# A change to a kernel

A Trainium2 kernel in raw Bass. Each change is traced through the code before it is run; then its result is given, and at the end why.

## The inputs

From the reference program:

~~~python
D_MODEL = 1024
BATCH = 1
SEQ = 512
DEPTH = 1
HEAD_DIM = 64
DIFF_HEADS = 4
DIFF_V_DIM = 2 * HEAD_DIM
DSA_HEADS = 4
DSA_LATENT = 128
DSA_V_DIM = 64
IDX_HEADS = 8
IDX_DIM = 32
DSA_TOPK_MAX = 256
MOBA_HEADS = 4
MOBA_BLOCK = 256
MOBA_TOPK_MAX = 3
N_BUCKETS = 32
MAX_DISTANCE = 128
N_BIAS_HEADS = DIFF_HEADS + DSA_HEADS + MOBA_HEADS
D_FF = 4 * D_MODEL
Q_BLOCK = 128
MOBA_Q_CHUNK = 32
EPS = 1e-6
A_Q = DIFF_HEADS * 2 * HEAD_DIM
A_K = DIFF_HEADS * 2 * HEAD_DIM
A_V = DIFF_HEADS * DIFF_V_DIM
B_Q = DSA_HEADS * DSA_LATENT
B_KV = DSA_LATENT
B_IQ = IDX_HEADS * IDX_DIM
B_IK = IDX_DIM
B_IW = IDX_HEADS
C_QKV = MOBA_HEADS * HEAD_DIM
G_COLS = 3 * D_MODEL
SPLIT_SIZES = (A_Q, A_K, A_V, B_Q, B_KV, B_IQ, B_IK, B_IW, C_QKV, C_QKV, C_QKV, G_COLS)
IN_COLS = A_Q + A_K + A_V + B_Q + B_KV + B_IQ + B_IK + B_IW + 3 * C_QKV + G_COLS
DEPTH_2 = 2
DEEPNORM_ALPHA = (2 * DEPTH_2) ** 0.25
DEEPNORM_BETA = (8 * DEPTH_2) ** -0.25
LN_EPS = 1e-5
CONV_CH = D_MODEL
def setup_inputs(seed=0):
    out = dict(first_inputs(seed))
    for name, value in second_inputs(seed + 1).items():
        if name != "x":
            out[name + "_2"] = value
    return out
def setup_inputs(seed=0):
    import zlib
    import numpy as np
    out = dict(_drawn_inputs(seed))
    spreads = {}
    factors = {'norm_mix': 4.771,
     'gate_b': 8.0,
     'diff_subln': 7.499,
     'dsa_kv_norm': 8.0,
     'norm_mlp': 3.163,
     'even_conv_b_2': 8.0,
     'even_conv_ln_g_2': 8.0,
     'even_conv_ln_b_2': 8.0,
     'even_ssm_conv_b_2': 8.0,
     'even_d_skip_2': 8.0,
     'even_ssm_norm_g_2': 8.0,
     'odd_head_norm_g_2': 8.0}
    for name, (base, spread) in spreads.items():
        noise = np.random.default_rng([zlib.crc32(name.encode()), seed]).standard_normal(out[name].shape)
        drawn = base * np.exp(spread * noise) if base else spread * noise
        out[name] = __import__('jax').numpy.asarray(drawn.astype(out[name].dtype))
    for name, factor in factors.items():
        out[name] = (out[name] * factor).astype(out[name].dtype)
    return out
~~~

## The kernel

This version passes the check below. Parts that the changes do not touch are left out, as marked.

~~~python
import math
from contextlib import ExitStack
import numpy as np
import concourse.bass as bass
from concourse import mybir
F32 = mybir.dt.float32
F32R = mybir.dt.float32r
ALU = mybir.AluOpType
ACT = mybir.ActivationFunctionType
AX = mybir.AxisListType
P = 128
D = 1024
# ... lines 13 to 16 left out
TAKEN = -3.0e38
HEADS = 4
DH = 64
IDX_HEADS = 8
IDX_DIM = 32
BUCKETS = 32
TOPK = min(256, S // 4)
FF = 4 * D
FC = FF // P
LAM_INIT = 0.8 - 0.6 * math.exp(0.0)
COL_AQ, COL_AK, COL_AV, COL_BQ = 0, 512, 1024, 1536
COL_BKV = 2048
COL_IQ = COL_BKV + 128
COL_IK = COL_IQ + 256
COL_IW = COL_IK + 32
COL_CQ = COL_IW + 8
COL_CK = COL_CQ + 256
COL_CV = COL_CK + 256
COL_G = COL_CV + 256
ALPHA = 4 ** 0.25
CONV_W = 31
SSM_CONV = 4
SSM_HEADS = 16
XBC = D + 2 * 2 * 128
XBC_C = XBC // P
EV_VAL, EV_GATE, EV_Z, EV_XBC, EV_DT = 0, D, 2 * D, 3 * D, 3 * D + XBC
GLA_HEADS = 4
GLA_C = 64
OD_Q, OD_K, OD_V, OD_G, OD_LOW = 0, 512, 1024, 2048, 3072
GLA_RANK = 16
MEM = 256
WC = 128
# ... lines 49 to 55 stand in the diff
TAIL = LEAD = 3
Q_PLACES = {1: (2, 5, 8, 10), 2: (1, 3, 5, 8, 10)}
OUT_ORDER = [(t + j, half) for t in (0, 2) for half in range(2) for j in range(2)]
O_LEAD = 8192
MOD_ROWS = (2, 3)
ADA_PLACES = tuple(4864 + 1024 * j for j in range(7)) + tuple(14848 + 1024 * j for j in range(6))
ADA_LATE = 40
STEPS = range(16)
XBC_ORDER = (0, 1, 2, 3, 8, 10, 4, 5, 6, 7, 9, 11)
XBC_FIRST = 10
def t5_bucket(n):
    n = np.maximum(n, 0)
    nf = np.maximum(n, 1).astype(np.float32)
    half = BUCKETS // 2
    large = half + (np.log(nf / np.float32(half)) / np.float32(math.log(128 / half)) * np.float32(half)).astype(np.int32)
    return np.where(n < half, n, np.minimum(large, BUCKETS - 1))
def shape_constants():
    i = np.arange(P)
    ident = np.eye(P, dtype=np.float32)
    upper = (i[:, None] <= i[None, :]).astype(np.float32)
    seg_mask = np.where(i[:, None] <= i[None, :], 0.0, NEG).astype(np.float32)
    again = np.tile((np.arange(S) % GLA_C != 0).astype(np.float32), (P, 1))
    causal = np.zeros((P, S), np.float32)
    causal[:, S - P:] = np.where(i[:, None] >= i[None, :], 0.0, NEG)
    square = np.concatenate([ident, upper, seg_mask, again, causal, ident[::-1]], axis=1)
    width = 640
    dist = (S - 1) - np.arange(width)
    onehot = np.zeros((BUCKETS + 1, width), np.float32)
    bucket = t5_bucket(dist)
    for m in range(width):
        onehot[bucket[m], m] = 1.0
    onehot[BUCKETS] = np.where(dist < 0, NEG, 0.0)
# ... lines 88 to 90 left out
        self.sem, self.name, self.known = sem, name, known
        self.count, self.marks = 0, {}
    def up(self, *mark, by=1):
        self.count += by
        if mark:
            self.marks[mark] = self.count
        return by
# ... lines 98 to 102 left out
    def wait_ge(self, progress, *mark):
        value = mark[0] if isinstance(mark[0], int) else progress.at(*mark)
        if value > self.seen.get(progress.name, 0):
            self.seen[progress.name] = value
            self.e.wait_ge(progress.sem, value)
class Ring:
    def __init__(self, name, bufs, rings, after=None):
        self.bufs, self.after, self.known = bufs, after, rings.known and rings.known[name]
        self.place, self.freed, self.n = {}, {}, 0
        self.holds, self.out, self.before = [None] * len(bufs), set(), {}
# ... lines 113 to 131 left out
        self.before[key] = progress.name, count
# ... lines 133 to 158 left out
class Unit:
    def __init__(self, name, m, dram, x="X", tokens=S, split=True, first=True, final=True, pair=False, out=None,
# ... lines 161 to 164 left out
        self.kc, self.cols = dram[0].shape[0] // P, sum(d.shape[1] for d in dram)
        self.n = self.raw = self.raw_before = self.high = self.high_before = self.room = None
        self.low = "dve"
# ... lines 168 to 170 left out
def columns_of(name, w, c0, cols, x, tokens=S, lead=False):
    return [Unit(name, m, [w[:, c0 + m * P:c0 + (m + 1) * P]], x, tokens, pair=lead and m == 0) for m in range(cols // P)]
def in_parts(name, parts, groups):
    return [Unit(name, m, [w[:, m * P:(m + 1) * P]], x, first=p == 0, final=p == len(parts) - 1, out=(name, m),
                 apart=group == groups[-1])
            for group in groups for p, (w, x) in enumerate(parts) for m in group]
def plan(A):
# ... lines 178 to 215 left out
    for j, name in enumerate(("b second", "b fill", "b third")):
# ... lines 217 to 229 left out
    def mlp(stage, w1, w2, x):
        plans[stage, "ff1"] = after_norm((stage, "ff1"), columns_of(("ff1", stage), w1, 0, FF, x))
        if stage == 0:
            for j, u in enumerate(ada[ADA_LATE:]):
# ... lines 234 to 246 left out
    plans["ev xbc"], plans["ev xbc end"] = units[:XBC_FIRST], units[XBC_FIRST:]
# ... lines 248 to 259 left out
    for n, u in enumerate(yout):
# ... lines 261 to 291 left out
    plans["gla low"] = [Unit("low", 0, [odd[:, OD_LOW:OD_LOW + GLA_RANK]], "X7")]
# ... lines 293 to 307 left out
    for name, us in plans.items():
        if name[-1] == "lead":
            first = every.index(us[0])
            for j, u in enumerate(us):
                u.high, u.room = HIGH_SLOTS + j, every[first - TAIL - 1]
            us[-1].raw = RAW_SLOTS
    for j, u in enumerate(plans["mod"][:len(ADA_PLACES)]):
        u.raw = RAW_SLOTS + 1 + j
    raw_users, high_users, raws, highs = {}, {}, 0, 0
    for n, u in enumerate(every):
# ... lines 318 to 320 left out
        if u.split and u.high is None:
            u.high, highs = highs % HIGH_SLOTS, highs + 1
        u.raw_before, raw_users[u.raw] = raw_users.get(u.raw), u
        if u.split:
            u.high_before, high_users[u.high] = high_users.get(u.high), u
    by_name = {(u.name, u.m): u for u in every}
    for u in every[by_name["cv", 0].n:by_name["gate", KC].n] + every[by_name["evv", 1].n:by_name["yout", KC - 1].n + 1]:
        u.low = "pool"
    plans["y lead"][1].low = plans["y lead"][2].low = "dve"
    plans["project parts"] = [project[:2]] + [[u] for u in project[2:]]
    return plans, every, by_name
def program(nc, A, out, schedule):
    ctx = ExitStack()
    with ctx:
# ... lines 335 to 342 left out
        low_by = {"dve": dve, "pool": pool}
# ... lines 344 to 364 left out
        high_slots += [area_of(arena_r, O_LEAD + j * KC * WC) for j in range(LEAD)]
        raw_slots.append([area_of(a, O_LEAD + LEAD * KC * WC) for a in (arena, arena_r)])
        raw_slots += [[area_of(a, o) for a in (arena, arena_r)] for o in ADA_PLACES]
        const = sb("const", [P, 4 * P + 2 * S])
        ones = sb("ones", [P, P])
        vec = sb("vec", [P, 6, P])
        stat = sb("stat", [P, 3, S])
        sq = sb("sq", [P, 2, S])
        eps_t = sb("eps", [P, 4])
        lamb = sb("lamb", [P, 3 * P])
        modc = sb("modc", [P, 7 * KC])
        soft = sb("soft", [P, 64])
        gates = sb("gates", [P, 2, S])
        gbh = sb("gbh", [P, 24])
        ident = const[:, 0:P]
        upper = const[:, P:2 * P]
        seg_mask = const[:, 2 * P:3 * P]
        again = const[:, 3 * P:3 * P + S]
        causal = const[:, 3 * P + S:3 * P + 2 * S]
        flip = const[:, 3 * P + 2 * S:4 * P + 2 * S]
        banks = [ctx.enter_context(nc.psum_tensor(f"ps{i}", [P, 512], F32)) for i in range(8)]
        def area(off, *shape, r=False):
            n = int(np.prod(shape))
            assert off + n <= ARENA, (off, shape)
            v = (arena_r if r else arena)[:, off:off + n]
            if len(shape) == 2:
                v = v.rearrange("p (a b) -> p a b", a=shape[0])
            if len(shape) == 3:
                v = v.rearrange("p (a b c) -> p a b c", a=shape[0], b=shape[1])
            return v, off + n
        def chunks(a, kc, cols):
            return a[:, 0:kc * cols].rearrange("p (k c) -> p k c", k=kc)
        def flat(u, r):
# ... lines 398 to 403 stand in the diff
        att_out = Ring("att_out", banks[7:8], rings)
        att4 = Ring("att4", banks[4:8], rings)
        sq_rings = {}
        before = None
        EVEN_SQ = ("conv", "g0", "g1")
        for st in ("mix", "n0", "r0", "r1", "conv", "g0", "g1") + tuple((i, j) for i in (1, 2) for j in range(3)):
            if st not in EVEN_SQ[1:]:
                before = Ring(f"sq {st}", [sq[:, 0, :], sq[:, 1, :]], rings, after=before)
            sq_rings[st] = before
        gate_ring = Ring("gates", [gates[:, j, :] for j in range(2)], rings)
        ada_late_ring = Ring("ada late", [gates[:, j, 0:2 * P].rearrange("p (a b) -> p a b", a=2) for j in range(2)], rings)
        st_ring = Ring("soft", [soft[:, 4 * j:4 * j + 4] for j in range(8)], rings)
        xin, o1 = area(0, NT, D)
        packs, _ = area(o1, 6, P)
        pack_lists = [
            [("norm_mix", 8), ("gate_b", 24), ("norm_mlp", 8), ("norm_final", 8), ("diff_subln", 1),
             ("dsa_kv_norm", 1), ("ada_b", 48), ("c", 8)],
            [("even_conv_b_2", 8), ("even_conv_ln_g_2", 8), ("even_conv_ln_b_2", 8),
             ("even_ssm_conv_b_2", 12), ("even_ssm_norm_g_2", 8), ("even_ssm_conv_w_2", 48),
             ("odd_b_gate_2", 4), ("odd_head_norm_g_2", 2)],
            [("ln_g_2", 48), ("ln_b_2", 48)],
        ]
        col = {}
        for n, names in enumerate(pack_lists):
            at = 0
            for name, rows in names:
                col[name] = (n, at, rows)
                at += rows
        conv_rows = A["even_conv_w_2"][0].rearrange("t (m p) -> (t m) p", p=P)
        def pack_rows(name):
            a = A[name]
            while len(a.shape) > 1:
# ... lines 436 to 566 left out
        low, o = area(o, S)
# ... lines 568 to 586 left out
        def half_place(u, half):
            if u.apart:
                return lin if half == 0 or u.m == KC - 1 else att4, (*u.out, half), slice(0, HALF)
# ... lines 590 to 620 left out
        tap_slots |= {("xbc", m): 1 for m in XBC_ORDER[8:XBC_FIRST]} | {("xbc end",): 6}
        tap_slots |= {("scan", st): 3 if st < 14 else 2 if st == 14 else 0 for st in STEPS}
        out_items = plans["y lead"] + plans["y out"]
        tap_slots |= {("y out", i): 0 if isinstance(u, Step) else (4 if i < 12 else 3) if u.name != "yout" else 2 if i < 3 else 5
                      for i, u in enumerate(out_items)}
# ... lines 626 to 647 left out
        def sync_program(e):
# ... lines 649 to 656 left out
            for u in units:
# ... lines 658 to 668 left out
                for d in u.dram:
                    dst = chunks(raw_slots[u.raw][0], u.kc, u.cols)[:, :, c:c + d.shape[1]]
# ... lines 671 to 679 left out
        def tensor_program(e):
# ... lines 681 to 689 left out
                    for j in range(u.tokens // P):
                        if u.name == "iw":
                            last = e.matmul(b[:, j * 8:(j + 1) * 8], g[0:8, j * P:(j + 1) * P], ident[0:8, 0:8],
                                            start=True, stop=True)
                        elif u.name == "dt":
                            last = e.transpose(b[:, j * 16:(j + 1) * 16], g[0:16, j * P:(j + 1) * P], ident[0:16, 0:16])
                        else:
                            last = e.transpose(b[:, j * P:(j + 1) * P], g[:, j * P:(j + 1) * P], ident)
                    last.then_inc(pe.sem, pe.up("turn", u.name, u.m))
                    gate_ring.free(pe, "turn", u.name, u.m)
            def bank_of(u):
                if not u.first:
                    return lin.of(*u.out)
                b, freed = lin.take(*u.out)
                w.wait_ge(*freed)
                return b
            def half_bank(u, half):
                ring, key, cols = half_place(u, half)
                if not u.first or half and not u.apart:
                    return ring.of(*key)[:, cols]
                b, freed = ring.take(*key)
                w.wait_ge(*freed)
                return b[:, cols]
            def tail_products(u, half):
                b, hs = half_bank(u, half), HALVES[half]
                hi, lo = chunks(high_flat(u), u.kc, u.cols), chunks(flat(u, 1), u.kc, u.cols)
                if half and not u.apart:
                    w.wait_ge(dve, "h", stage_of(u), u.m, 0)
                for k in range(u.kc):
                    xh, xl = chunk_of(u, k)
                    w.wait_ge(act, "high", u.n)
                    w.wait_ge(act, "xh", u.x, k)
# ... lines 722 to 728 stand in the diff
                hs = HALVES[half]
                outs = [(lin.of(*u.out) if half else bank_of(u))[:, hs] for u in us]
                for k in range(KC):
                    for u, b in zip(us, outs):
                        hi, lo = chunks(high_flat(u), u.kc, u.cols), chunks(flat(u, 1), u.kc, u.cols)
                        xh, _ = chunk_of(u, k)
# ... lines 735 to 741 stand in the diff
                lows = [(k, u, b) for k in range(KC) for u, b in zip(us, outs)]
                if us[0].room is None:
                    lows.sort(key=lambda v: v[1].n)
                for k, u, b in lows:
                    hi = chunks(high_flat(u), u.kc, u.cols)
                    _, xl = chunk_of(u, k)
                    w.wait_ge(dve, "xl", u.x, k, half)
                    last = e.matmul(b, hi[:, k, :], xl[:, hs], start=False, stop=k == KC - 1)
                    if half and k == KC - 1:
                        last.then_inc(pe.sem, pe.up("unit", u.n))
            def half_sums(st, half):
                hs = HALVES[half]
                if st in BLOCK_NORMS:
                    b, freed = att4.take("m", st, half)
                    w.wait_ge(*freed)
                    w.wait_ge(pool, "sums", st, KC - 2, half)
                    e.matmul(b[:, 0:HALF], ones[:, :], acc_s[:, hs], start=True, stop=False)
                    w.wait_ge(dve, "h", st, KC - 1, half)
                    e.matmul(b[:, 0:HALF], ones[:, :], hT[:, KC - 1, hs], start=False, stop=True).then_inc(
                        pe.sem, pe.up("m", st, half))
                b, freed = att4.take("q", st, half)
                w.wait_ge(*freed)
                w.wait_ge(dve, "sumq", st, KC - 2, half)
                e.matmul(b[:, 0:HALF], ones[:, :], acc_q[:, hs], start=True, stop=False)
                w.wait_ge(act, "sq", st, KC - 1, half)
                e.matmul(b[:, 0:HALF], ones[:, :], sq_rings[st].of(st, KC - 1, half)[:, hs], start=False, stop=True).then_inc(
                    pe.sem, pe.up("q", st, half))
                sq_rings[st].free(pe, st, KC - 1, half)
            def half_norm(st, tail, lead=None):
                for u in tail:
                    tail_products(u, 0)
                tail_products(tail[0], 1)
                half_sums(st, 0)
                for u in tail[1:]:
                    tail_products(u, 1)
                if lead:
                    lead_products(lead, 0, lambda: half_sums(st, 1), 2)
                    lead_products(lead, 1)
                else:
                    half_sums(st, 1)
            def products(us, part=None, ks=None):
                if ks is None:
                    ks = range(us[0].kc) if part is None else range(part * KC // 2, (part + 1) * KC // 2)
                outs = [(lin.of(*u.out) if ks[0] else bank_of(u))[0:u.cols, 0:u.tokens] for u in us]
                for k in ks:
                    for u, b in zip(us, outs):
                        hi, lo = chunks(high_flat(u), u.kc, u.cols), chunks(flat(u, 1), u.kc, u.cols)
                        xh, xl = chunk_of(u, k)
                        w.wait_ge(act, "high", u.n)
                        w.wait_ge(act, "xh", u.x, k)
# ... lines 792 to 798 stand in the diff
            def ada_total(m):
                b, freed = att_now[0].take("ada", m)
                w.wait_ge(*freed)
                w.wait_ge(dve, "ada sum", m)
                two_parts(b[:, 0:1], m)
            def two_parts(b, m):
                a = ada_place(m).of(m)
                e.matmul(b, a[:, 0, :], ones[:, 0:1], start=True, stop=False)
                e.matmul(b, a[:, 1, :], ones[:, 0:1], start=False, stop=True).then_inc(pe.sem, pe.up("ada", m))
                ada_place(m).free(pe, m)
            def mod_rows(b, i):
                k = MOD_ROWS[i]
                for h in range(2):
                    u = mods[2 * k + h]
                    w.wait_ge(d_raw[u.raw], "unit", u.n)
                    w.wait_ge(dve, "cond")
                    for j in range(KC):
                        at = i * 16 + h * KC + j
                        last = e.matmul(b[:, at:at + 1], flat(u, 0)[:, j * P:(j + 1) * P], cond[:, k, :], start=True, stop=True)
                last.then_inc(pe.sem, pe.up("mod rows", i))
            def memory_turn(li, k):
                b, freed = att_now[0].take("mem", li, k)
                w.wait_ge(*freed)
                w.wait_ge(d_mem[li], "mem")
                for kk in range(2):
                    for t in range(2):
                        last = e.transpose(b[:, kk * MEM + t * P:kk * MEM + (t + 1) * P],
                                           mem[:, t, (k + kk) * P:(k + kk + 1) * P], ident)
                last.then_inc(pe.sem, pe.up("mem", li, k))
            def run(stage):
                run_units(plans[stage])
            def run_units(steps):
# ... lines 831 to 914 left out
            for i, part in enumerate(plans["project parts"]):
# ... lines 916 to 945 left out
            for i in range(17):
                if i < 16:
                    h, qt = tiles[i]
                    for m in range(2):
                        rows = slice(DH * m, DH * (m + 1))
# ... lines 951 to 1004 left out
            def row_scores(name, h, qt):
                if name == "c":
                    rows = slice(DH * (h % 2), DH * (h % 2 + 1))
# ... lines 1008 to 1014 left out
            def moba_fill(i):
                for u in plans["moba", i]:
                    products([u], ks=range(0 if u.name == "branch" else KC // 2, u.kc))
# ... lines 1018 to 1021 left out
            def dsa_fill(j):
                for u in dsa_units[j]:
                    products([u], ks=range(0 if u.name == "branch" else KC // 2 if j == 2 else AHEAD, u.kc))
# ... lines 1025 to 1104 left out
            def scan_inputs(c, g):
                cs = slice(c * P, (c + 1) * P)
# ... lines 1107 to 1112 left out
            def scan_groups(c, g):
                cs = slice(c * P, (c + 1) * P)
# ... lines 1115 to 1143 left out
            run_units(plans["ev xbc end"][:1])
            scan_decay(1)
            run_units(plans["ev xbc end"][1:])
# ... lines 1147 to 1150 left out
                if st == 1:
                    scan_groups(0, 1)
                scan_output(st)
                if st == 0:
                    products(plans["scan", 1], 0)
                if q4 == 0:
                    scan_inputs(c, 1)
                    if c:
                        scan_groups(c, 1)
                elif c < NT - 1 and q4 == 1:
                    scan_state(c, 0)
                elif c < NT - 1 and q4 == 2:
                    scan_inputs(c + 1, 0)
                    scan_groups(c + 1, 0)
                elif c < NT - 1:
                    scan_state(c, 1)
                if st == STEPS[-1]:
                    products(plans["scan", st], ks=(4, 5))
                    group_sums(0)
                    products(plans["scan", st], ks=(6, 7))
                elif st:
                    products(plans["scan", st | 1], st % 2)
            lead = plans["y lead"]
            def group_products(k, low):
                for u in lead[:2]:
                    b = lin.of(*u.out) if k or low else bank_of(u)
                    hi, lo = chunks(high_flat(u), u.kc, u.cols), chunks(flat(u, 1), u.kc, u.cols)
                    xh, xl = chunk_of(u, k)
                    w.wait_ge(act, "high", u.n)
                    if low:
                        w.wait_ge(dve, "xl", u.x, k)
                        e.matmul(b[:, :], hi[:, k, :], xl, start=False, stop=False)
# ... lines 1183 to 1189 stand in the diff
            for k in range(2):
                group_products(k, True)
            group_sums(1)
            for k in range(2, 4):
                group_products(k, True)
            products(lead[2:], 0)
            run("gated")
            products(lead[:2], 1)
            products(lead[2:], 1)
            run("y out")
            run_units(plans["conv wait"][:1])
            m_sum, freed = att4.take("m", "conv")
            w.wait_ge(*freed)
            q_sum, freed = att4.take("q", "conv")
            w.wait_ge(*freed)
            w.wait_ge(pool, "sums", "conv", KC - 2)
            e.matmul(m_sum[:, :], ones[:, :], acc_s, start=True, stop=False)
            w.wait_ge(pool, "sumq", "conv", KC - 2)
            e.matmul(q_sum[:, :], ones[:, :], conv_q, start=True, stop=False)
            w.wait_ge(act, "conv out", KC - 1)
            e.matmul(m_sum[:, :], ones[:, :], conv[:, KC - 1, :], start=False, stop=True).then_inc(pe.sem, pe.up("m", "conv"))
            w.wait_ge(act, "sq", "conv", KC - 1)
            e.matmul(q_sum[:, :], ones[:, :], sq_rings["conv"].of("conv", KC - 1), start=False, stop=True).then_inc(
                pe.sem, pe.up("q", "conv"))
            sq_rings["conv"].free(pe, "conv", KC - 1)
            run_units(plans["conv wait"][1:])
            for k in range(KC):
                run(("conv norm", k))
            flush()
            lin.back(3)
            att4.back(3)
            def cross_attention(stage):
# ... lines 1222 to 1276 left out
            run("gla low")
            run("gla first")
            for hd in range(4):
# ... lines 1280 to 1282 left out
                w.wait_ge(act, "low", 0)
                e.matmul(b[:, :], wg2[0:GLA_RANK, hd * P:(hd + 1) * P], low[0:GLA_RANK, :], start=True, stop=True).then_inc(
# ... lines 1285 to 1297 left out
            for t in range(NT):
                ts_ = slice(t * P, (t + 1) * P)
# ... lines 1300 to 1317 left out
            for t in range(NT):
# ... lines 1319 to 1323 left out
                for half in range(2):
                    n = 2 * t + half
                    hs = slice(half * GLA_C, (half + 1) * GLA_C)
# ... lines 1327 to 1370 left out
        def scalar_program(e):
# ... lines 1372 to 1377 left out
            def round_ahead(n):
                while rounded[0] <= split_to[n]:
                    u = units[rounded[0]]
                    rounded[0] += 1
                    if u.split:
# ... lines 1383 to 1387 left out
                        e.activation(high_flat(u), flat(u, 0), ACT.Copy).then_inc(act.sem, act.up("high", u.n))
            def flush():
                while turned:
# ... lines 1391 to 1393 left out
                    cols = slice(u.m * P, (u.m + 1) * P)
# ... lines 1395 to 1400 left out
                    elif u.name == "cv":
                        w.wait_ge(pool, "cv zero")
                        for par in range(2):
                            h = slice(par * DH, (par + 1) * DH)
                            e.activation(cv[:, :, 2 * u.m + par, h], src[:, :, h], ACT.Copy).then_inc(
                                act.sem, act.up("stored", u.name, u.m))
                    else:
                        dst = {"av": av, "ov": gv}.get(u.name, vv)
                        e.activation(dst[:, :, cols], src, ACT.Copy).then_inc(act.sem, act.up("stored", u.name, u.m))
# ... lines 1410 to 1459 left out
            def half_norm(st, tail, lead, high):
# ... lines 1461 to 1468 left out
                for k in range(2):
                    high(k, 0)
                square_half(tail[1], 1)
                for k in range(2, 4):
                    high(k, 0)
                square_half(tail[2], 1)
                at = 7 if lead else 5
                for k in range(4, at):
                    high(k, 0)
                moments(st, 1)
                if lead:
                    high(KC - 1, 0)
                root(st, 1)
                for k in range(at + (1 if lead else 0), KC):
                    high(k, 0)
                if lead:
                    round_ahead(lead[0].n)
                for k in range(KC):
                    high(k, 1)
# ... lines 1488 to 1497 left out
            def evacuate(u):
# ... lines 1499 to 1501 left out
                b = lin.of(*u.out)[0:u.cols, 0:u.tokens]
# ... lines 1503 to 1506 left out
                elif name in TURNED:
# ... lines 1508 to 1510 left out
                    copy(g[0:u.cols, 0:u.tokens], b, "turned", name, m)
# ... lines 1512 to 1514 left out
                elif name in ("kv", "ik", "low"):
                    w.wait_ge(pe, "unit", u.n)
                    copy({"kv": kvT, "ik": ik}.get(name, low[0:GLA_RANK, :]), b, name, m)
# ... lines 1518 to 1583 left out
            def run_steps(steps):
                steps = list(steps)
                while steps:
                    u = steps.pop(0)
                    if isinstance(u, Step):
                        if u.name != "ada end":
# ... lines 1590 to 1633 left out
            for i, part in enumerate(plans["project parts"]):
# ... lines 1635 to 1743 left out
            def mlp(st, bias=None):
                run(((st, "ff1"), "lead"))
                for n, u in enumerate(plans[st, "ff1"]):
# ... lines 1747 to 1797 left out
            nexts = dict(zip(plans["ev gv"] + plans["ev xbc"], plans["ev gv"][1:] + plans["ev xbc"] + plans["ev xbc end"]))
            for i, u in enumerate(plans["ev gv"]):
# ... lines 1800 to 1856 left out
            run_steps(plans["ev xbc end"][:1])
            scan_decay(1)
            conv_out("xbc end")
            run_steps(plans["ev xbc end"][1:])
# ... lines 1861 to 1926 left out
            def layer_high(st):
                def high(k, half):
# ... lines 1929 to 1932 left out
                return high
# ... lines 1934 to 1996 left out
            run("gla low")
# ... lines 1998 to 2016 left out
            for i in range(2):
# ... lines 2018 to 2022 left out
                w.wait_ge(dve, "to end", i)
                e.activation(to_end[:, i, :, :], to_end[:, i, :, :], ACT.Exp, scale=1.0 / 16.0).then_inc(
                    act.sem, act.up("to end", i))
# ... lines 2026 to 2084 left out
            run((2, "out"))
            layer_rstd((2, 0))
            def mixer_high(k):
                w.wait_ge(dve, "norm", (2, 0), k)
                e.activation(XH[:, k, :], hT[:, k, :], ACT.Identity, bias=ln_b((2, 0), k), scale=1.0).then_inc(
                    act.sem, act.up("xh", "X9", k))
            for k in range(KC):
                if k:
                    mixer_high(k - 1)
                run((2, "norm", k))
            mixer_high(KC - 1)
            for n in range(3):
                layer_biases((2, 0))(n)
            run((2, "kv"))
            flush()
            run((2, "q"))
            cross_attention(2)
            half_norm((2, 2), plans[(2, "ff2"), "tail"], None, last_bias)
            for t, half in OUT_ORDER:
                if t % 2:
                    w.wait_ge(pe, "out", t, half)
                    copy(ot[:, t, half * 512:(half + 1) * 512], att4.of("out", t, half)[:, :], "out", t, half)
                    att4.free(act, "out", t, half)
        def vector_program(e):
            w = Once(e)
            lowered = [0]
            att_now = [att]
            first_of = {}
            def lower_ahead(n):
                while lowered[0] <= split_to[n]:
                    u = units[lowered[0]]
                    lowered[0] += 1
# ... lines 2117 to 2124 stand in the diff
            def add_square(st, i):
                if i:
                    w.wait_ge(act, "sq", st, i)
                    if i > 1:
                        w.wait_ge(dve, "sumq", st, i - 1)
                    acc = squares_of(st)
                    e.tensor_tensor(acc, acc, sq_rings[st].of(st, i), ALU.add).then_inc(dve.sem, dve.up("sumq", st, i))
                    sq_rings[st].free(dve, st, i)
            def residual(u, half=None):
                name, m, st = u.name, u.m, stage_of(u)
                hs = slice(0, S) if half is None else HALVES[half]
                ring, key, cols = (lin, u.out, hs) if half is None else half_place(u, half)
                b, h = ring.of(*key)[:, cols], hT[:, m, hs]
                mark = ("h", st, m) if half is None else ("h", st, m, half)
                w.wait_ge(pe, *(("half", u.n) if half == 0 else ("unit", u.n)))
                if st == "r0":
                    w.wait_ge(dve, "mod", 23)
                    e.scalar_tensor_tensor(out=h, in0=b, scalar=gate(0, m), in1=h, op0=ALU.mult, op1=ALU.add).then_inc(
                        dve.sem, dve.up(*mark))
                elif st == "r1":
                    w.wait_ge(dve, "mod", 47)
                    e.scalar_tensor_tensor(out=h, in0=b, scalar=gate(1, m), in1=h, op0=ALU.mult, op1=ALU.add).then_inc(
                        dve.sem, dve.up(*mark))
                else:
                    if st in BEFORE:
                        w.wait_ge(act, "hb", BEFORE[st], m)
                    if name == ("out", 1):
                        w.wait_ge(dve, "yout", m)
                    e.scalar_tensor_tensor(out=h, in0=h, scalar=1.0 if name == ("out", 1) else ALPHA, in1=b,
                                           op0=ALU.mult, op1=ALU.add).then_inc(dve.sem, dve.up(*mark))
                if half != 0 or u.apart:
                    ring.free(dve, *key)
# ... lines 2157 to 2163 left out
            def half_norm(st, tail, lead, center, norm, low):
# ... lines 2165 to 2187 left out
                if lead:
                    for k in range(6):
                        low(k, 0)
                for k in range(3):
                    center(k, 1)
                if lead:
                    for k in range(6, KC):
                        low(k, 0)
# ... lines 2196 to 2199 left out
                if lead:
                    for k in range(KC):
                        low(k, 1)
                    lower_ahead(lead[0].n)
            def variance(st, half):
                if st in BLOCK_NORMS:
# ... lines 2206 to 2208 left out
                    e.scalar_tensor_tensor(out=rstd[:, hs], in0=att4.of("q", st, half)[:, 0:HALF], scalar=1.0 / D,
                                           in1=msq[:, hs], op0=ALU.mult, op1=ALU.subtract).then_inc(
# ... lines 2211 to 2298 left out
            def ada_sum(u):
                a, freed = ada_place(u.m).take(u.m)
                wt = chunks(flat(u, 0), KC, P)
# ... lines 2302 to 2315 left out
            def memory_part(li, k):
                b = att_now[0].of("mem", li, k)
                w.wait_ge(act, "xh", ("mem", li), k)
                e.tensor_tensor(mem_low[:, k:k + 2, :], b[:, :].rearrange("p (a b) -> p a b", a=2),
                                mem_high[:, k:k + 2, :].bitcast(F32), ALU.subtract).then_inc(
# ... lines 2321 to 2356 left out
            def mod_sum(k):
                for h in range(2):
# ... lines 2359 to 2361 left out
                    if k == 0:
                        e.tensor_scalar(mod_sums[h], flat(u, 0), cond[:, k, :], None, ALU.mult).then_inc(
                            dve.sem, dve.up("mod sum", u.m))
                    else:
                        w.wait_ge(dve, summed[h])
                        e.scalar_tensor_tensor(out=mod_sums[h], in0=flat(u, 0), scalar=cond[:, k, :], in1=mod_sums[h],
# ... lines 2368 to 2406 left out
            for k in range(KC):
# ... lines 2408 to 2410 left out
                e.scalar_tensor_tensor(out=XL[:, k, :], in0=sq_rings["n0"].of(k), scalar=shift(0, k), in1=XH[:, k, :].bitcast(F32),
                                       op0=ALU.add, op1=ALU.subtract).then_inc(dve.sem, dve.up("xl", "X0", k))
# ... lines 2413 to 2421 left out
            e.tensor_tensor(lam[:, 2:3], lam[:, 1:2], lam[:, 0:1], ALU.subtract).then_inc(dve.sem, dve.up())
# ... lines 2423 to 2581 left out
            def merged_low(k):
                w.wait_ge(pool, "merged", KC + k)
                w.wait_ge(act, "xh", "X1", k)
                e.scalar_tensor_tensor(out=XL[:, k, :], in0=merged[:, k, :], scalar=0.5, in1=XH[:, k, :].bitcast(F32),
                                       op0=ALU.mult, op1=ALU.subtract).then_inc(dve.sem, dve.up("xl", "X1", k))
# ... lines 2587 to 2609 left out
            def modulated_low(k, half):
# ... lines 2611 to 2613 left out
                e.scalar_tensor_tensor(out=XL[:, k, hs], in0=mlp_in[:, k, hs], scalar=shift(1, k),
                                       in1=XH[:, k, hs].bitcast(F32), op0=ALU.add, op1=ALU.subtract).then_inc(
# ... lines 2616 to 2638 left out
            def final_low(k, half):
# ... lines 2640 to 2642 left out
                e.tensor_tensor(XL[:, k, hs], hT[:, k, hs], XH[:, k, hs].bitcast(F32), ALU.subtract).then_inc(
# ... lines 2644 to 2655 left out
            def step_widths(taps):
# ... lines 2657 to 2670 left out
                e.scalar_tensor_tensor(out=sc1, in0=sc2, scalar=-1.0, in1=sc1, op0=ALU.add, op1=ALU.subtract).then_inc(
# ... lines 2672 to 2680 left out
                e.tensor_tensor(sc4, sc3, sc1, ALU.subtract).then_inc(dve.sem, dve.up("dt log"))
# ... lines 2682 to 2695 left out
            for i, u in enumerate(plans["ev gv"]):
# ... lines 2697 to 2733 left out
            def scan_output(st):
                c, q4 = divmod(st, 4)
                cs = slice(c * P, (c + 1) * P)
# ... lines 2737 to 2789 left out
            end_taps = slot_taps["xbc end",]
            run_steps(plans["ev xbc end"][:1])
# ... lines 2792 to 2800 left out
            run_steps(plans["ev xbc end"][1:])
# ... lines 2802 to 2852 left out
            def norm_of(st, src, g, fill, finish):
# ... lines 2854 to 2861 left out
                e.scalar_tensor_tensor(out=rstd, in0=b2[:, :], scalar=1.0 / D, in1=msq, op0=ALU.mult, op1=ALU.subtract).then_inc(
                    dve.sem, dve.up("var", st))
                att_now[0].free(dve, "q", st)
                def center(k):
                    e.tensor_tensor(src(k), src(k), mean, ALU.subtract).then_inc(dve.sem, dve.up("centered", st, k))
# ... lines 2867 to 2887 left out
            def conv_low(k):
                w.wait_ge(act, "xh", "X4", k)
                e.scalar_tensor_tensor(out=XL[:, k, :], in0=conv[:, k, :], scalar=0.5, in1=XH[:, k, :].bitcast(F32),
                                       op0=ALU.mult, op1=ALU.subtract).then_inc(dve.sem, dve.up("xl", "X4", k))
# ... lines 2892 to 2896 left out
            def block_norm(st, tail, lead):
                def center(k, half):
                    hs = HALVES[half]
                    w.wait_ge(act, "mean", st, half)
                    e.tensor_tensor(hT[:, k, hs], hT[:, k, hs], mean[:, hs], ALU.subtract).then_inc(
# ... lines 2902 to 2910 left out
                def low(k, half):
# ... lines 2912 to 2914 left out
                    e.scalar_tensor_tensor(out=XL[:, k, hs], in0=hT[:, k, hs], scalar=ln_column("ln_b_2", st, k),
                                           in1=XH[:, k, hs].bitcast(F32), op0=ALU.add, op1=ALU.subtract).then_inc(
                        dve.sem, low_done(NORMED[st], k, half))
                half_norm(st, tail, lead, center, norm, low)
            def cross_attention(stage):
# ... lines 2920 to 2939 left out
                for i, tile in enumerate(tiles):
# ... lines 2941 to 2958 left out
            run("gla low")
# ... lines 2960 to 2983 left out
            for i in range(2):
                w.wait_ge(dve, "one plus", i)
                e.scalar_tensor_tensor(out=exps[:, i, :, :], in0=sums_[:, i, :, :], scalar=-1.0, in1=exps[:, i, :, :],
                                       op0=ALU.add, op1=ALU.subtract).then_inc(dve.sem, dve.up("left", i))
# ... lines 2988 to 2994 left out
            for i in range(2):
                w.wait_ge(dve, "left over", i)
                e.tensor_tensor(logs[:, i, :, :], logs[:, i, :, :], exps[:, i, :, :], ALU.subtract).then_inc(dve.sem, dve.up("log", i))
            run(("gla gate", 2))
            for i in range(2):
                w.wait_ge(dve, "log", i)
                e.scalar_tensor_tensor(out=gates_[:, i, :, :], in0=gates_[:, i, :, :], scalar=0.0, in1=logs[:, i, :, :],
                                       op0=ALU.min, op1=ALU.subtract).then_inc(dve.sem, dve.up("gates", i))
# ... lines 3003 to 3009 left out
            for i in range(2):
                two = slice(2 * i, 2 * i + 2)
                w.wait_ge(dve, "dec")
                for hd in range(2 * i, 2 * i + 2):
                    e.tensor_tensor(to_end[:, i, hd % 2, :].rearrange("p (n c) -> p n c", c=GLA_C),
                                    dec[:, hd, :].unsqueeze(2).to_broadcast([P, 8, GLA_C]),
                                    bcs[:, hd, :].rearrange("p (n c) -> p n c", c=GLA_C), ALU.subtract).then_inc(
                        dve.sem, dve.up("to end", i))
# ... lines 3018 to 3022 left out
                w.wait_ge(act, "to end", i)
# ... lines 3024 to 3053 left out
            def head_low(half):
                hs = HALVES[half]
                for k in range(KC):
                    w.wait_ge(act, "xh", "X8", k, half)
                    w.wait_ge(dve, "gated", k, half)
                    e.tensor_tensor(XL[:, k, hs], gT[:, k, hs], XH[:, k, hs].bitcast(F32), ALU.subtract).then_inc(
                        dve.sem, low_done("X8", k, half))
            for t in range(NT):
                ts_ = slice(t * P, (t + 1) * P)
# ... lines 3063 to 3088 left out
            head_low(0)
            head_gates(1)
            head_norm(1)
            head_low(1)
            run((2, "out first"))
            run((2, "out"))
            def mixer_low(k):
                w.wait_ge(act, "xh", "X9", k)
                w.wait_ge(dve, "norm", (2, 0), k)
                e.scalar_tensor_tensor(out=XL[:, k, :], in0=hT[:, k, :], scalar=ln_column("ln_b_2", (2, 0), k),
                                       in1=XH[:, k, :].bitcast(F32), op0=ALU.add, op1=ALU.subtract).then_inc(
                    dve.sem, dve.up("xl", "X9", k))
            norm_of((2, 0), lambda k: hT[:, k, :], lambda k: ln_column("ln_g_2", (2, 0), k),
                    lambda k: run((2, "norm", k)), mixer_low)
            run((2, "kv"))
            run((2, "q"))
            cross_attention(2)
            block_norm((2, 2), plans[(2, "ff2"), "tail"], None)
            for t, half in OUT_ORDER:
                if t % 2 == 0:
                    w.wait_ge(pe, "out", t, half)
                    e.tensor_copy(ot[:, t, half * 512:(half + 1) * 512], att4.of("out", t, half)[:, :]).then_inc(
                        dve.sem, dve.up("out", t, half))
                    att4.free(dve, "out", t, half)
        def gpsimd_program(e):
            w = Once(e)
            lowered = [0]
            def lower_ahead(n):
                while lowered[0] <= split_to[n]:
                    u = units[lowered[0]]
                    lowered[0] += 1
                    if u.split and u.low == "pool":
# ... lines 3121 to 3130 stand in the diff
                    if i > 1:
                        w.wait_ge(pool, pool.count)
                    elif st in BEFORE:
                        w.wait_ge(dve, "norm", BEFORE[st], KC - 1)
                    else:
                        w.wait_ge(act, "sq", st, 0)
                    e.tensor_tensor(acc_s, src(0) if i == 1 else acc_s, src(i), ALU.add).then_inc(pool.sem, pool.up("sums", st, i))
            def add_input_half(u, half):
                st, hs = stage_of(u), HALVES[half]
                w.wait_ge(dve, "h", st, u.m, half)
                w.wait_ge(pool, "sums", st, u.m - 1, half) if u.m > KC - TAIL else w.wait_ge(pool, "sums", st, u.m - 1)
                e.tensor_tensor(acc_s[:, hs], acc_s[:, hs], hT[:, u.m, hs], ALU.add).then_inc(
                    pool.sem, pool.up("sums", st, u.m, half))
            def block_norm(st, tail):
                for u in tail[:2]:
                    lower_ahead(u.n)
                    add_input_half(u, 0)
                lower_ahead(tail[2].n)
                for u in tail[:2]:
                    add_input_half(u, 1)
            def evacuate(u):
                name, m = u.name, u.m
                if not u.final:
                    return
                if name == "branch" and m >= KC:
                    w.wait_ge(dve, "branch", m)
                    w.wait_ge(dve, "branch", m % KC)
                    if m < 2 * KC:
                        w.wait_ge(pool, "merged", 2 * KC + m % KC)
                    e.tensor_tensor(merged[:, m % KC, :], merged[:, m % KC, :], gate_place(m).of("gate", m), ALU.add).then_inc(
                        pool.sem, pool.up("merged", m))
                    gate_place(m).free(pool, "gate", m)
# ... lines 3163 to 3216 left out
            for j, name in enumerate(("even_dt_bias_2", "even_a_log_2", "even_d_skip_2")):
# ... lines 3218 to 3241 left out
            following = dict(zip(plans["ev gv"] + plans["ev xbc"], plans["ev gv"][1:] + plans["ev xbc"] + plans["ev xbc end"]))
            for i, u in enumerate(plans["ev gv"]):
# ... lines 3244 to 3273 left out
            run_steps(plans["ev xbc end"][:1])
            conv_inputs("xbc end")
            run_steps(plans["ev xbc end"][1:])
# ... lines 3277 to 3293 left out
            for i, u in enumerate(out_items):
# ... lines 3295 to 3316 left out
            run("gla low")
# ... lines 3318 to 3385 left out
~~~

## The check

Each version is built for the chip and then run in the instruction-level simulator with its race detector on. The run must end, and the outputs must be finite and agree with the reference within bounds. A version can fail by a data race, a semaphore race, a deadlock, NaN or inf, wrong values, a read of memory that it has not written, or a refusal by the build. The simulator fills memory that was never written with NaN and refuses most reads of bytes that still belong to an earlier tile.

## Change 1, to the kernel above

~~~diff
--- before.py
+++ after.py
@@ -49,7 +49,7 @@
 RAW_SLOTS = 5
 HIGH_SLOTS = 3
 SPLIT_AHEAD = HIGH_SLOTS - 1
-LOW_PIECE = 256
+LOW_PIECE = {"pool": 256, "dve": 512}
 ARENA = 25728
 HALF = S // 2
 HALVES = (slice(0, HALF), slice(HALF, S))
@@ -398,6 +398,11 @@
             return raw_slots[u.raw][r][:, 0:u.kc * u.cols]
         def high_flat(u):
             return high_slots[u.high][:, 0:u.kc * u.cols]
+        def pieces(u, size):
+            end = u.kc * u.cols
+            return enumerate(slice(c, min(c + size, end)) for c in range(0, end, size))
+        def piece_of(u, k, size):
+            return ((k + 1) * u.cols - 1) // size
         lin = Ring("lin", banks[0:4], rings)
         att = Ring("att", banks[4:8], rings)
         att3 = Ring("att3", banks[4:7], rings, after=att)
@@ -722,7 +727,7 @@
                     e.matmul(b, hi[:, k, :], xh[:, hs], start=u.first and k == 0, stop=False)
                     w.wait_ge(dve, "xl", u.x, k)
                     e.matmul(b, hi[:, k, :], xl[:, hs], start=False, stop=False)
-                    w.wait_ge(low_by[u.low], "low", u.n)
+                    w.wait_ge(low_by[u.low], "low", u.n, piece_of(u, k, LOW_PIECE[u.low]))
                     last = e.matmul(b, lo[:, k, :], xh[:, hs], start=False, stop=u.final and k == u.kc - 1)
                 last.then_inc(pe.sem, pe.up(*(("unit", u.n) if half else ("half", u.n))))
             def lead_products(us, half, sums=None, sums_at=4):
@@ -735,7 +740,7 @@
                         w.wait_ge(act, "high", u.n)
                         w.wait_ge(act, "xh", u.x, k, half)
                         e.matmul(b, hi[:, k, :], xh[:, hs], start=k == 0, stop=False)
-                        w.wait_ge(low_by[u.low], "low", u.n)
+                        w.wait_ge(low_by[u.low], "low", u.n, piece_of(u, k, LOW_PIECE[u.low]))
                         e.matmul(b, lo[:, k, :], xh[:, hs], start=False, stop=False)
                     if sums and k == sums_at:
                         sums()
@@ -792,7 +797,7 @@
                         e.matmul(b, hi[:, k, :], xh, start=u.first and k == 0, stop=False)
                         w.wait_ge(dve, "xl", u.x, k)
                         e.matmul(b, hi[:, k, :], xl, start=False, stop=False)
-                        w.wait_ge(low_by[u.low], "low", u.n)
+                        w.wait_ge(low_by[u.low], "low", u.n, piece_of(u, k, LOW_PIECE[u.low]))
                         last = e.matmul(b, lo[:, k, :], xh, start=False, stop=u.final and k == u.kc - 1)
                         if k == u.kc - 1:
                             last.then_inc(pe.sem, pe.up("unit", u.n))
@@ -1183,7 +1188,7 @@
                     else:
                         w.wait_ge(act, "xh", u.x, k)
                         e.matmul(b[:, :], hi[:, k, :], xh, start=k == 0, stop=False)
-                        w.wait_ge(low_by[u.low], "low", u.n)
+                        w.wait_ge(low_by[u.low], "low", u.n, piece_of(u, k, LOW_PIECE[u.low]))
                         e.matmul(b[:, :], lo[:, k, :], xh, start=False, stop=False)
             for k in range(4):
                 group_products(k, False)
@@ -2117,8 +2122,10 @@
                     if u.split and u.low == "dve":
                         w.wait_ge(d_raw[u.raw], "unit", u.n)
                         w.wait_ge(act, "high", u.n)
-                        e.tensor_tensor(flat(u, 1), flat(u, 0), high_flat(u).bitcast(F32), ALU.subtract).then_inc(
-                            dve.sem, dve.up("low", u.n))
+                        low, raw_, high = flat(u, 1), flat(u, 0), high_flat(u).bitcast(F32)
+                        for i, s in pieces(u, LOW_PIECE["dve"]):
+                            e.tensor_tensor(low[:, s], raw_[:, s], high[:, s], ALU.subtract).then_inc(
+                                dve.sem, dve.up("low", u.n, i))
             def low_part(o, i, high, source, k):
                 w.wait_ge(act, "xh", source, k)
                 e.tensor_tensor(o, i, high.bitcast(F32), ALU.subtract).then_inc(dve.sem, dve.up("xl", source, k))
@@ -3121,10 +3128,9 @@
                         w.wait_ge(d_raw[u.raw], "unit", u.n)
                         w.wait_ge(act, "high", u.n)
                         low, raw_, high = flat(u, 1), flat(u, 0), high_flat(u).bitcast(F32)
-                        for c in range(0, u.kc * u.cols, LOW_PIECE):
-                            s = slice(c, min(c + LOW_PIECE, u.kc * u.cols))
+                        for i, s in pieces(u, LOW_PIECE["pool"]):
                             e.tensor_tensor(low[:, s], raw_[:, s], high[:, s], ALU.subtract).then_inc(
-                                pool.sem, pool.up("low", u.n))
+                                pool.sem, pool.up("low", u.n, i))
             def add_input(st, i, src, *mark):
                 if i:
                     w.wait_ge(act if st == "conv" else dve, *mark, i)
~~~

### Trace

**Step 1. Hunks in order.**
- Header: `LOW_PIECE` changes from the integer 256 to `{"pool": 256, "dve": 512}`.
- After `high_flat`: adds `pieces(u, size)`, giving numbered slices of the flat weight tile, and `piece_of(u, k, size)`, the piece number for chunk k.
- `tail_products`, `lead_products`, `products`, `group_products`: the PE wait `"low", u.n` becomes `"low", u.n, piece_of(...)` on `low_by[u.low]`.
- Vector `lower_ahead`: one subtraction becomes several of at most 512 columns, each incrementing the dve semaphore under `("low", u.n, i)`.
- GpSimd `lower_ahead`: the same 256-column pieces as before, each now with its own mark.

**Step 2. Do the pieces cover the tile?** With `kc = 8`, `cols = 128`, `end` is 1024.
- Vector: `range(0, 1024, 512)` gives 0:512 as i=0 and 512:1024 as i=1.
- GpSimd: 0:256, 256:512, 512:768, 768:1024 as i=0..3.
- The "low" unit has 16 columns: `end` is 128, so one piece 0:128, from `min(c + size, end)`.
- An 8-column unit with kc 8 has `end` 64, one piece.

No column is dropped or written twice.

**Step 3. Is `piece_of` the piece that finishes chunk k?** `chunks` views the tile as `"p (k c) -> p k c"`, so chunk k is columns k·cols to (k+1)·cols−1.
- Vector, 128 columns: k=0 gives 127//512 = 0; k=3 gives 511//512 = 0; k=4 gives 639//512 = 1; k=7 gives 1023//512 = 1.
- GpSimd: k=0 gives 0, k=1 gives 255//256 = 0, k=2 gives 383//256 = 1, k=7 gives 3.
- A straddling chunk, say 40 columns with size 256 at k=6: columns 240 to 279, 279//256 = 1. The chunk also needs piece 0.

Does waiting for the later piece cover the earlier one? `up` does `self.count += by` and stores the running count, so the mark of piece 1 includes the increment of piece 0. The wait needs both increments.

The index never exceeds the last: for k = kc−1 it is (end−1)//size, the last number `pieces` yields. Every mark waited on is therefore recorded.

**Step 4. Does an intermediate semaphore value really mean that piece i has landed?** On VectorE the queue is strict FIFO and the increment is attached to the producing instruction, firing on its completion. For GpSimd, the Trainium skill's GPSIMD page says an instruction completes when reads and writes of all eight cores are done, with data landed in SBUF, and that completion gates whoever waits on its semaphore. Could piece i+1 increment before piece i, so a count is met by different increments? Each core works through instructions in order, so all eight finishing i+1 implies all eight finished i. The page's warning concerns a later Pool instruction reading partitions written by another core. The pieces are elementwise, and each reads only columns it writes itself plus `high`, so that warning has no victim here.

**Step 5. Is the in-place subtraction safe when cut up?** `raw_slots` hold `[area_of(a, o) for a in (arena, arena_r)]`: two views at the same offset. If these are the same bytes, `low[:, s]` overwrites `raw_[:, s]`. Piece i reads and writes the same slice; piece 1 reads 512:1024, which piece 0 never writes. ScalarE also reads the raw tile, in `e.activation(high_flat(u), flat(u, 0), ACT.Copy)`, but `w.wait_ge(act, "high", u.n)` precedes all pieces and that activation is one whole-tile instruction. No same-engine read-after-write arises between neighbouring pieces.

**Step 6. PE reads piece 0 while the vector engine writes piece 1: a race?** PE at k=0..3 reads `lo[:, k, :]`, columns 0 to 511; the writer touches 512 to 1023. Disjoint bytes. PE at k=4 waits for piece 1. The `hi` tile is read by both, which conflicts with nothing. The `hi` products never touch `lo`.

**Step 7. Does slot reuse still have an order?** The raw and high slots are refilled after their previous user; the waits in lines 658-668 and 1383-1387 are left out. What matters is whether PE's `("unit", u.n)` still implies every lowering piece finished.
- `products`: the increment is at `k == u.kc - 1`, whose preceding wait is the last piece.
- `tail_products`: both halves loop all k; the `last` matmul follows the last piece's wait.
- `lead_products`: the first loop runs all KC chunks with `lo`, up to the last piece, and `("unit", u.n)` comes after it in the `xl` loop.
- `group_products`: runs k 0..3 only; the unit is finished by `products(lead[:2], 1)` with k 4..7, ending on the last piece.

So the unit mark still carries the writer's final increment, in a chain that any wait on it inherits.

**Step 8. Does `Once` skip a needed wait?** It keeps the greatest value seen per progress name and skips smaller ones; counts are monotonic, so skipping is sound. In `products` over two units interleaved, u0 piece 0, u1 piece 0, u0 piece 1: u1 is lowered after u0, so its piece 0 count exceeds u0's piece 1, and the latter is skipped as already met. Earlier the wait was for the whole tile; a later wait that used to be skipped by it is now emitted instead if its count exceeds the greatest value seen.

**Step 9. Can the finer waits deadlock?** Each new target is at most the old target in position within the same writer stream. The lowering is still issued at the same point, with the same two waits before it. A cycle would need a later target, and none exists.

**Step 10. Names and operands.** `low`, `raw_`, `high` in the vector `lower_ahead` are assigned locally, so the outer `low` area is shadowed only there. The unit called "low" marks `("low", 0)` on act through `copy`, a different progress and a two-part tuple; no clash. In `group_products`, the parameter `low` is not used in the new expression, only `u.low` and the string. Slices of fp32/fp32r SBUF tiles at 1024- or 2048-byte offsets are aligned. Both inputs start at partition 0, so the two-quadrant rule of the Trainium skill's VectorE page is not engaged.

A wait on the old two-part mark in a left-out line would find no mark; none is printed outside the diff. Likewise a left-out name `pieces` rebinding the helper cannot be checked.

**Step 11. Weighing.** No fault follows from the printed lines. The riskiest new access is PE's read of `lo[:, 3, :]` while VectorE still writes 512:1024; `((k + 1) * u.cols - 1) // size` gives piece 0 for columns up to 511 and closes it. The forecast is a pass, with the remaining doubt on unseen lines.

Verdict before the run: it passes the check (chance of passing: 92 in 100).

### Result

The version passed the check. It also gave the right result on a Trainium2 chip.

## Why change 1 passed

A near version deadlocked:

~~~text
DeadlockException: Deadlock detected!
simulate(): machine quiescent with 74 timeline(s) still parked — deadlock:
  core 0 I-10267: parked on SemWait { wait: SyncWait { sync_type: semaphore, id: 101, ant_name: Some("s_act"), wait_mode: sem_ge_imm, wait_value: Some(425), wait_reg: None }, receive_overhead_ns: 35 }
  core 0 I-13528: parked on SemWait { wait: SyncWait { sync_type: semaphore, id: 102, ant_name: Some("s_dve"), wait_mode: sem_ge_imm, wait_value: Some(820), wait_reg: None }, receive_overhead_ns: 29 }
[cut]
~~~

From that version to this one:

~~~diff
--- before.py
+++ after.py
@@ -2124,7 +2124,7 @@
                         w.wait_ge(act, "high", u.n)
                         low, raw_, high = flat(u, 1), flat(u, 0), high_flat(u).bitcast(F32)
-                        for n, s in pieces(u, LOW_PIECE["dve"]):
+                        for i, s in pieces(u, LOW_PIECE["dve"]):
                             e.tensor_tensor(low[:, s], raw_[:, s], high[:, s], ALU.subtract).then_inc(
-                                dve.sem, dve.up("low", u.n, n))
+                                dve.sem, dve.up("low", u.n, i))
             def low_part(o, i, high, source, k):
                 w.wait_ge(act, "xh", source, k)
@@ -3129,7 +3129,7 @@
                         w.wait_ge(act, "high", u.n)
                         low, raw_, high = flat(u, 1), flat(u, 0), high_flat(u).bitcast(F32)
-                        for n, s in pieces(u, LOW_PIECE["pool"]):
+                        for i, s in pieces(u, LOW_PIECE["pool"]):
                             e.tensor_tensor(low[:, s], raw_[:, s], high[:, s], ALU.subtract).then_inc(
-                                pool.sem, pool.up("low", u.n, n))
+                                pool.sem, pool.up("low", u.n, i))
             def add_input(st, i, src, *mark):
                 if i:
~~~

The place most easily broken is the name of the new loop's counter. Both `lower_ahead(n)` functions run `while lowered[0] <= split_to[n]:`, and Python rereads `n` on every trip. `for i, s in pieces(...)` leaves `n` alone, so every unit up to the caller's limit is lowered.

The near version wrote `for n, s in pieces(...)`. After a 1024-column unit, `n` is 1 in the vector program and 3 in the GpSimd program, so the next test reads `split_to[1]` or `split_to[3]`. Those entries are not printed. Likely they are small, so the loop stops early, and lowerings that the caller asked for are put off or never issued.

The tensor program still waits on `"low", u.n, piece_of(...)`. The message shows parked waits for `s_act` 425 and `s_dve` 820 among 74 timelines. It names neither the engines parked nor the units; the pair is likely a consequence of the lowerings put off. The naming rule is Python's, read from the code.

The pieces themselves are sound: `((k + 1) * u.cols - 1) // size` names the piece that ends chunk k, and `up` counts cumulatively.

The trace in hindsight. Steps 2, 3, 6 and 7 decided the pass: coverage, the piece that ends a chunk, disjoint columns, and the unit mark still following the last piece.

The one gap is the risk that the near version met. Step 10 checked that `low` is shadowed only locally, but never compared the counter `i` with the parameter `n` that the `while` test rereads. Step 9's "still issued at the same point" depends on exactly that and was not tested against the loop.

Step 7 rested partly on left-out refill waits. The pass settles, for the simulator, step 10's doubts about an unseen two-part mark or a rebinding of `pieces`. The chip's right result was reported separately.

To carry over. When a loop is added inside a function whose enclosing `while` test rereads a parameter, check that the new loop's variables do not rebind that parameter, since the enclosing loop can then stop early and leave other engines' waits unmet.
